# A change to a kernel

A Trainium2 kernel in raw Bass. Each change is traced through the code before it is run; then its result is given, and at the end why.

## The inputs

From the reference program:

~~~python
D_MODEL = 1024
BATCH = 1
SEQ = 256
DEPTH = 2
DEC_BATCH = 8
DEC_SEQ = 8
PAST_LEN = 1024
PAGE_SIZE = 128
HEAD_DIM = 64
N_MIX_HEADS = D_MODEL // HEAD_DIM
A_HEADS = 6
B_HEADS = 5
C_HEADS = N_MIX_HEADS - A_HEADS - B_HEADS
C_DK = 64
C_DV = HEAD_DIM
D_MIX = (A_HEADS + B_HEADS) * HEAD_DIM + C_HEADS * C_DV
D_FF = 2816
MOBA_BLOCK = 256
MOBA_TOPK = 3
MOBA_Q_BLOCK = 16
FOX_Q_BLOCK = 128
HGRN_CHUNK = 64
ROPE_THETA = 10000.0
FOX_BIAS_INIT = 2.0
EPS = 1e-6
NEG_BIG = -1e30
IN_SPLIT_SIZES = (A_HEADS * HEAD_DIM,) * 3 + (B_HEADS * HEAD_DIM,) * 3 + (B_HEADS,) + (C_HEADS * C_DK, C_HEADS * C_DK, C_HEADS * C_DV, C_HEADS * C_DV)
D_IN = sum(IN_SPLIT_SIZES)
kernel_name = 'hymba_moba_fox_hgrn2_macaron_step'
~~~

The reference program's inputs, by name, type and shape:

~~~text
x_prompt: float32 [1, 256, 1024]
x_sample: float32 [8, 8, 1024]
cache_moba_k: float32 [2, 80, 128, 6, 64]
cache_moba_v: float32 [2, 80, 128, 6, 64]
cache_fox_k: float32 [2, 80, 128, 5, 64]
cache_fox_v: float32 [2, 80, 128, 5, 64]
cache_fox_logf: float32 [2, 80, 128, 5]
state_hgrn: float32 [2, 8, 5, 64, 64]
page_table: int32 [8, 8]
norm_ffn1_g: float32 [2, 1024]
ffn1_w_gate: float32 [2, 1024, 2816]
ffn1_w_up: float32 [2, 1024, 2816]
ffn1_w_down: float32 [2, 2816, 1024]
norm_mix_g: float32 [2, 1024]
w_in: float32 [2, 1024, 3397]
fox_f_bias: float32 [2, 5]
hgrn_lb_logits: float32 [2, 320]
hgrn_norm_g: float32 [2, 64]
w_out: float32 [2, 1024, 1024]
norm_ffn2_g: float32 [2, 1024]
ffn2_w_gate: float32 [2, 1024, 2816]
ffn2_w_up: float32 [2, 1024, 2816]
ffn2_w_down: float32 [2, 2816, 1024]
norm_final_g: float32 [1024]
~~~

## The kernel

This version passes the check below. Parts that the changes do not touch are left out, as marked.

~~~python
import itertools
from contextlib import ExitStack
import numpy as np
import concourse.bass as bass
from concourse import mybir
F32 = mybir.dt.float32
F32R = mybir.dt.float32r
I32 = mybir.dt.int32
U32 = mybir.dt.uint32
ALU = mybir.AluOpType
ACT = mybir.ActivationFunctionType
AX = mybir.AxisListType
ds = bass.ds
D, SEQ, DEPTH, DB, DS = 1024, 256, 2, 8, 8
# ... lines 15 to 17 left out
NS = DB * DS
NT = SEQ + NS
KT_D = D // 128
FT = FF // 128
# ... lines 22 to 29 left out
ROWS = 112
LEVELS = 7
_THIRD = [0, 128, 192]
_col = {}
_c = 0
for _n, _w in (("qa", AW), ("ka", AW), ("va", AW), ("qf", BW), ("kf", BW), ("vf", BW), ("ff", BH),
               ("qc", BW), ("fc", BW), ("ic", BW), ("gc", BW)):
# ... lines 37 to 51 stand in the diff
              ("fox_k_prompt", "fox_k_sample", BW), ("fox_v_prompt", "fox_v_sample", BW))
KEY_OUTS, VALUE_OUTS = (0, 2), (1, 3)
ROW_GROUPS = ("ka", "kf", "va", "vf", "ic")
ROPED = [T["qa"] + j for j in range(3)] + [T["ka"] + j for j in range(3)]
HEADS = [(h // 2, h % 2) for h in range(AH + BH)]
HEADS5 = [(0, 0), (0, 1), (1, 0), (1, 1), (2, 1)]
ORD = [0, 2, 1, 3, 4]
HCOL = [0, 64, 128, 192, 320]
GU, DOWN, WIN, WOUT = FT // 2, 6, WIN_CHUNKS // 2, 4
OFF = {"ffn1": 0, "down1": GU, "win": GU + DOWN, "wout": GU + DOWN + WIN,
       "ffn2": GU + DOWN + WIN + WOUT, "down2": 2 * GU + DOWN + WIN + WOUT}
USES = 2 * GU + 2 * DOWN + WIN + WOUT
C, _w0 = {}, 0
for _n, _w in (("ident", 128), ("ones", 128), ("blk", 128), ("perm", 128), ("cos", NT), ("sin", NT),
# ... lines 66 to 68 left out
    C[_n] = (_w0, _w)
    _w0 += _w
NC_COLS = _w0
def constants():
# ... lines 73 to 115 left out
    for e, (g, at) in enumerate(((0, 0), (0, 8), (1, 0), (1, 8), (0, 16))):
        bsel[64 + e, g, at:at + DS] = 1.0
# ... lines 118 to 128 left out
    for L in range(DEPTH):
# ... lines 130 to 152 left out
UNIT = {name: n for n, name in enumerate(ring_units())}
# ... lines 154 to 156 left out
def ring_reads():
    reads, previous, done, last = {}, {}, {}, {}
    for name in ring_units():
        bank, act = ring_bank(*name), read_by_act(name)
        done[bank, act] = done.get((bank, act), 0) + 1
        reads[name] = done[bank, act]
# ... lines 163 to 166 left out
class Chain:
    def __init__(self, eng, sem):
        self.eng, self.sem, self.base, self.n = eng, sem, 0, 0
    def mark(self, ins):
        self.n += 1
        return ins.then_inc(self.sem, 1)
    def catch_up(self):
        self.eng.wait_ge(self.sem, self.base + self.n)
    def link(self, ins):
        self.mark(ins)
# ... lines 177 to 183 left out
def trunk(nc, a, outs):
    ctx = ExitStack()
    with ctx:
        def sb(name, shape, dt=F32, into=ctx):
            return into.enter_context(nc.sbuf_tensor(name, shape, dt))
        def sem(name):
            return ctx.enter_context(nc.semaphore(name))
# ... lines 191 to 205 left out
        rstd = sb("rstd", [128, NT])
# ... lines 207 to 210 left out
        raw = [sb(f"raw{s}", [128, 8, 256]) for s in range(2)]
# ... lines 212 to 215 left out
        with ExitStack() as r0:
            whi.append(sb("whi1", [128, 8, 256], F32R, r0))
            wlo.append(sb("wlo1", [128, 8, 256], F32R, r0))
# ... lines 219 to 227 left out
        P = sb("P", [128, 32 * NT + 64])
        pt = lambda n: P[:, n * NT:(n + 1) * NT]
# ... lines 230 to 257 left out
        mixed = P[:, T["va"] * NT:(T["va"] + 8) * NT].rearrange("p (j t) -> p j t", j=8)
# ... lines 259 to 268 left out
        spread_values = [x[0:NS, 0:512] for x in (b[0], P[:, T["qc"] * NT:], P[:, T["fc"] * NT:], b[3], b[2])]
        a_blocks = idle[:, 2352:2352 + CH * 256].rearrange("p (h t) -> p h t", h=CH)
        a_cross = idle[:, 0:CH * 128].rearrange("p (h t) -> p h t", h=CH)
        PS = ctx.enter_context(nc.psum_tensor("PS", [128, 8, 512], F32))
# ... lines 273 to 283 left out
        vector_step, scalar_step = sem("vector_step"), sem("scalar_step")
        raw_in = [sem(f"raw_in{s}") for s in range(2)]
        hi_done = [sem(f"hi_done{s}") for s in range(2)]
        split_done = [sem(f"split_done{s}") for s in range(2)]
        w_free = [sem(f"weights_free{s}") for s in range(2)]
        gate_ready, gate_scaled, silu_done, up_ready, up_used, h_done = (
            sem(n) for n in ("gate_ready", "gate_scaled", "silu_done", "up_ready", "up_used", "h_done"))
# ... lines 291 to 297 stand in the diff
        rows_turned, rows_copied_dve, rows_copied_act = sem("rows_turned"), sem("rows_copied_dve"), sem("rows_copied_act")
        prompt_scores_ready, prompt_probs_ready, prompt_probs_turned, prompt_probs_copied, prompt_out_ready, prompt_out_copied, prompt_max_ready, prompt_exp_ready, prompt_scores_read = (
            sem(n) for n in ("prompt_scores_ready", "prompt_probs_ready", "prompt_probs_turned", "prompt_probs_copied", "prompt_out_ready", "prompt_out_copied",
                             "prompt_max_ready", "prompt_exp_ready", "prompt_scores_read"))
        rec_own_sums_done = sem("rec_own_sums_done")
        rec_sigmoids_ready, rec_qk_ready, rec_logf_ready = (sem(n) for n in ("rec_sigmoids_ready", "rec_qk_ready", "rec_logf_ready"))
        decay_logs_ready, decays_ready, level_factors_ready, level_products_ready, level_products_taken, cross_products_copied = (sem(n) for n in ("decay_logs_ready", "decays_ready", "level_factors_ready", "level_products_ready", "level_products_taken", "cross_products_copied"))
# ... lines 305 to 335 left out
        def tile_done(eng, j, first_ready, n, s, use):
            if j == 0:
                eng.wait_ge(first_ready, n + 1)
            else:
                eng.wait_ge(w_free[s], use + 2)
# ... lines 341 to 343 left out
        def _(sp):
            def fill(s, use, parts):
                sp.wait_ge(split_done[s], use + 1)
                for n, (dst, src) in enumerate(parts):
                    ins = sp.dma_start(dst, src)
                    ins.then_inc(raw_in[s], 16 if len(parts) == 2 else 32)
            def gu_chunk(f, L, i):
                u = L * USES + OFF[f"ffn{f + 1}"] + i
                for s, w in ((0, wg[f]), (1, wu[f])):
                    fill(s, u, [(raw[s][:, :, :], gu_v(w)[:, ds(L * 8, 8), ds(i * 256, 256)])])
            def down_chunks(f, L):
                wdv = wd[f].rearrange("l (k p) n -> p (l k) n", p=128)
                with sp.Fori(0, 2) as m:
                    for n in range(6):
                        dp, kk = divmod(n, 3)
                        nk = 8 if kk < 2 else FT - 16
                        fill(n % 2, L * USES + OFF[f"down{f + 1}"] + m * 3 + n // 2,
                             [(raw[n % 2][:, 0:nk, :], wdv[:, ds(L * FT + kk * 8, nk), ds(m * 512 + dp * 256, 256)])])
            def wout_chunks(L, m):
                u = L * USES + OFF["wout"] + m
                rows = lambda r0, n: a["w_out"][ds(L, 1), r0:r0 + n, ds(m * 256, 256)]
                fill(0, u, [(raw[0][:, 0:5, :], rows(0, 640).rearrange("l (k p) n -> p (l k) n", p=128))])
                sp.wait_ge(split_done[1], u + 1)
                sp.dma_start(raw[1][0:64, 0, :], rows(640, 64).rearrange("l p n -> (l p) n")).then_inc(wout_in, 16)
                fill(1, u, [(raw[1][64:128, 0, :], rows(960, 64).rearrange("l p n -> (l p) n")),
                            (raw[1][:, 1:3, :], rows(704, 256).rearrange("l (k p) n -> p (l k) n", p=128))])
# ... lines 370 to 375 left out
            sp.dma_start(pages[:, :], a["page_table"].rearrange("(o b) n -> o (b n)", o=1)).then_inc(page_table_in, 16)
            sp.dma_start(K[:, 128:], a["consts"][:, 128:]).then_inc(tables_in, 16)
            sp.wait_ge(page_table_in, 16)
            for L in range(DEPTH):
                with sp.Fori(1, GU) as i:
                    gu_chunk(0, L, i)
                down_chunks(0, L)
# ... lines 383 to 391 stand in the diff
                    Q, s = L * DB + q, pg % 4
                    if q == 0 and pg < 4:
                        for w in range(2):
                            sp.wait_ge(split_done[w], L * USES + OFF["wout"] + 1)
                    else:
                        block, a_ = divmod(Q * NPG + pg - 4, 2)
                        sp.wait_ge(keys_turned, 3 * block + 2 + a_)
                    page = sp.value_load(pages[0:1, q * NPG + pg:q * NPG + pg + 1], min_val=0, max_val=NPOOL - 1)
                    sp.dma_start(key_pages[:, s, 0:AW], kmv[:, ds(page + L * NPOOL, 1), :].rearrange("p a c -> p (a c)")).then_inc(k_in[s], 16)
                    sp.dma_start(key_pages[:, s, AW:AW + BW], kfv[:, ds(page + L * NPOOL, 1), :].rearrange("p a c -> p (a c)")).then_inc(k_in[s], 16)
                def store_tokens(groups):
                    for g in groups:
                        op, os, w = TOKEN_OUTS[g]
                        pv = outs[op].rearrange("l b (n p) h d -> p (l b n) (h d)", p=128)
                        sv = outs[os].rearrange("l b t h d -> l (b t) (h d)")
# ... lines 407 to 413 stand in the diff
                                     ).then_inc(states_in, 16)
                sp.wait_ge(forget_copied, L + 1)
                sp.wait_ge(rows_copied_dve, L * 8 + 3)
                sp.wait_ge(rows_copied_act, L * 7 + 3)
                store_tokens(KEY_OUTS)
                sp.dma_start(outs["fox_logf_prompt"].rearrange("l b (n p) h -> p (l b n) h", p=128)[:, ds(L * 2, 2), :],
                             tokf[:, 0:2, :]).then_inc(out_tok, 16)
                sp.dma_start(outs["fox_logf_sample"].rearrange("l b t h -> l (b t) h")[ds(L, 1), :, :].rearrange("l t h -> (l t) h"),
# ... lines 422 to 427 left out
                for pg, g in zip((6, 7), VALUE_OUTS):
# ... lines 429 to 435 left out
                for j, (hs, p0) in enumerate(((0, 0), (2, 0), (4, 64))):
                    nh = 2 - p0 // 64
                    sp.dma_start(outs["hgrn_state_prompt"][ds(L, 1), 0, hs:hs + nh, :, :].rearrange("l h d e -> (l h d) e"),
                                 prompt_state[p0:128, j, :]).then_inc(out_st, 16)
                    sp.dma_start(outs["hgrn_state_sample"][ds(L, 1), :, hs:hs + nh, :, :].rearrange("l b h d e -> (l h d) b e"),
# ... lines 441 to 448 left out
                for s, w in ((0, wg[0]), (1, wu[0])):
                    fill(s, L * USES + USES, [(raw[s][:, :, :], gu_v(w)[:, ds(nl * 8, 8), 0:256])])
# ... lines 451 to 459 left out
            for s in range(2):
                sp.wait_ge(raw_in[s], 32 * (DEPTH * USES + 1))
        @block.gpsimd
        def _(pool):
# ... lines 464 to 474 left out
            for L in range(DEPTH):
# ... lines 476 to 481 left out
                    pg = 2 * (n % 2)
                    pool.tensor_copy(key_pages[:, pg:pg + 2, AW + BW:AW + BW + BH], past_of[:, L, q, 2 * n:2 * n + 2, :]).then_inc(past_in, 1)
                def load_values(q, half):
                    for pg in range(4 * half, 4 * half + 4):
                        pool.wait_ge(values_used, (L * DB + q) * NPG + pg + 1)
                        page = pool.value_load(pages[0:1, q * NPG + pg:q * NPG + pg + 1], min_val=0, max_val=NPOOL - 1)
                        pool.dma_start(value_pages[:, pg, 0:AW], vmv[:, ds(page + L * NPOOL, 1), :].rearrange("p a c -> p (a c)")).then_inc(v_in[pg], 16)
# ... lines 489 to 495 stand in the diff
                pool.memset(a_blocks[:, :, :], 0.0).then_inc(products_cleared, 1)
                add_past(2)
                for i in range(BLOCKS):
                    q, n = divmod(i, NBLK)
                    if i + 3 < BLOCKS:
                        add_past(i + 3)
                    if n >= 2 and q >= 1:
                        load_values(q, n - 2)
# ... lines 504 to 511 stand in the diff
                ch.link(act.activation(junk[:, :], cst("eps"), ACT.Sqrt))
                act.wait_ge(ms_ready, w + 1)
                act.activation(rstd[:, :], PS[:, 7, 0:NT], ACT.Sqrt, bias=cst("eps"), scale=1.0 / D).then_inc(rms_ready, 1)
            def split_x(w, dst, k):
                if w == 0:
                    act.wait_ge(x_ready, k + 1)
                else:
# ... lines 519 to 523 left out
            def gate_up(f, L, i):
                u = L * USES + OFF[f"ffn{f + 1}"] + i
                n = L * 2 * FT + f * FT + i * 2
                silu(n, 0)
                hi(0, u + 1)
                silu(n + 1, 1)
            def ffn(f, L, after):
                w0 = L * 3 + 2 * f
                u0 = L * USES + OFF[f"ffn{f + 1}"]
                hi(1, u0)
                norm(w0)
                hi(0, u0 + 1)
                for j in range(2):
                    silu(L * 2 * FT + f * FT + j, j)
                with act.Fori(1, GU) as i:
                    hi(1, u0 + i)
                    gate_up(f, L, i)
                u0 = L * USES + OFF[f"down{f + 1}"]
                for n in range(12):
                    hi((n + 1) % 2, u0 + (n + 1) // 2)
                    if n % 3 == 2 and after is not None:
# ... lines 545 to 547 left out
            with nc.allow_non_contiguous_dma(reason="small parameters"):
                for l in range(DEPTH):
                    for w, name in enumerate(("norm_ffn1_g", "norm_mix_g", "norm_ffn2_g")):
# ... lines 551 to 553 left out
                for l in range(DEPTH):
                    for j in range(3):
                        act.dma_start(lbt[:, l, j:j + 1], a["hgrn_lb_logits"][l, _THIRD[j]:_THIRD[j] + 128].rearrange("(p o) -> p o", o=1)).then_inc(small_in, 16)
# ... lines 557 to 563 left out
            hi(0, 0)
# ... lines 565 to 568 left out
            for L in range(DEPTH):
                ffn(0, L, xh)
                hi(1, L * USES + OFF["win"])
                norm(L * 3 + 1)
                def copy_rows(m):
                    g, tt = divmod(m, 3)
                    r = 128 if tt < 2 else NS
# ... lines 576 to 585 stand in the diff
                        act.activation(tmp[2][0:BH, :], tmp[1][0:BH, :], ACT.Exp, scale=-1.0).then_inc(z_exp, 1)
                        act.wait_ge(z_ready, L * 2 + 2)
                        act.activation(tmp[1][0:BH, :], tmp[2][0:BH, :], ACT.Ln).then_inc(z_exp, 1)
                    if c == 10:
                        copy_rows(1)
# ... lines 591 to 614 stand in the diff
                def copy_keys(i, u):
                    bank = ring_bank(L, "keys", i, u)
                    act.wait_ge(keys_turned, (L * BLOCKS + i) * 3 + u + 1)
                    if L * BLOCKS + i >= 2:
                        act.wait_ge(block_scores_done, L * BLOCKS + i - 1)
                    act.activation(keys_t[i % 2][:, 4 * u:4 * u + 4, :], PS[:, bank, :].rearrange("p (j c) -> p j c", j=4), ACT.Copy).then_inc(read_act[bank], 1)
                def block_exp(i):
# ... lines 622 to 736 left out
                hi(0, L * USES + OFF["wout"], 5)
                act.wait_ge(outputs_copied, (L + 1) * DB)
                act.activation(oh[:, :, SEQ:NT], mixed[:, :, SEQ:NT], ACT.Copy).then_inc(out_hi_ready, 1)
                for p in range(4):
                    u = L * USES + OFF["wout"] + p
                    act.wait_ge(wout_in, 16 * (L * 4 + p + 1))
                    hi(1, u, 3)
                    hi(0, u + 1, 5 if p < 3 else 8)
# ... lines 745 to 749 left out
        def _(dve):
# ... lines 751 to 755 left out
            def lo(s, use, nk=8, w=256):
                dve.wait_ge(hi_done[s], use + 1)
                dve.tensor_tensor(wlo[s][:, 0:nk, 0:w], raw[s][:, 0:nk, 0:w], whi[s][:, 0:nk, 0:w].bitcast(F32), ALU.subtract).then_inc(split_done[s], 1)
            def norm(w):
                dve.wait_ge(rms_ready, w + 1)
                dve.reciprocal(rstd[:, :], rstd[:, :]).then_inc(rstd_ready, 1)
            def low(w, k, hs, ls):
                dve.wait_ge(xh_ready, w * KT_D + k + 1)
                dve.scalar_tensor_tensor(ls[:, k, :], xt(k), gains[:, w * 8 + k:w * 8 + k + 1], hs[:, k, :].bitcast(F32),
                                         ALU.mult, ALU.subtract).then_inc(xl_ready, 1)
            def square(k):
                link(dve.tensor_tensor(tmp[2][:, :], xt(k), xt(k), ALU.mult))
                link(dve.tensor_tensor(sqsum[:, :], sqsum[:, :], tmp[2][:, :], ALU.add))
            def accumulate(w, p, scale, s, use, after):
                for j in range(2):
                    k = 2 * p + j
                    tile_done(dve, j, acc_ready, (w - 1) * 4 + p, s, use)
                    dve.scalar_tensor_tensor(xt(k), PS[:, 4 + k % 4, 0:NT], scale, xt(k), ALU.mult, ALU.add).then_inc(acc_used, 1)
# ... lines 774 to 776 left out
                    if after is not None:
                        low(w, k, *after)
                    if j == 1:
                        square(k)
            def ffn(f, L, after):
                w0 = L * 3 + 2 * f
                u0 = L * USES + OFF[f"ffn{f + 1}"]
                def gate(i, j):
                    tile_done(dve, j, gate_ready, L * 2 * GU + f * GU + i, 0, u0 + i)
                    dve.tensor_tensor(tmp[j][:, :], PS[:, j, 0:NT], rstd[:, :], ALU.mult).then_inc(gate_scaled, 1)
                def up(i, j):
# ... lines 788 to 790 left out
                    dve.tensor_tensor(tmp[2 + j][:, :], tmp[j][:, :], PS[:, 2 + j, 0:NT], ALU.mult).then_inc(up_used, 1)
                    dve.wait_ge(up_used, n + 3)
                    hs, ls = hh[:, ds(i * 2 + j, 1), :], hl[:, ds(i * 2 + j, 1), :]
                    t = tmp[2 + j][:, :].rearrange("p (o t) -> p o t", o=1)
                    link(dve.tensor_tensor(tmp[2 + j][:, :], tmp[2 + j][:, :], rstd[:, :], ALU.mult))
                    link(dve.tensor_scalar(hs, t, 1.0, None, ALU.mult))
# ... lines 797 to 818 left out
                u0 = L * USES + OFF[f"down{f + 1}"]
# ... lines 820 to 824 left out
            for s, n in ((split_done[0], 1), (split_done[1], 1), (w_free[0], 1), (w_free[1], 1), (gate_scaled, 2), (up_used, 2), (acc_used, 4),
                         (win_used, 4), (values_used, NPG)):
# ... lines 827 to 846 left out
            for k in range(KT_D):
                low(0, k, xh, xl)
# ... lines 849 to 877 left out
            for L in range(DEPTH):
                ffn(0, L, (xh, xl))
                lo(1, L * USES + OFF["win"])
# ... lines 881 to 883 left out
                def rope(n):
# ... lines 885 to 887 left out
                    link(dve.scalar_tensor_tensor(t1[:, :], pt(ROPED[n]), sc, cst("cos"), ALU.mult, ALU.mult))
                    link(dve.scalar_tensor_tensor(t2[:, :], PS[:, 4 + n % 2, 0:NT], sc, cst("sin"), ALU.mult, ALU.mult))
                    dve.tensor_tensor(pt(ROPED[n]), t1[:, :], t2[:, :], ALU.add).then_inc(roped, 1)
                z, e1, e2 = (tmp[j][0:BH, :] for j in range(3))
                def forget_logits():
                    dve.wait_ge(roped, L * 6 + 6)
                    link(dve.tensor_scalar(z, pt(T["ff"])[0:BH, :], fb[:, L:L + 1], None, ALU.add))
                    dve.scalar_tensor_tensor(e1, z, -1.0, z, ALU.mult, ALU.max).then_inc(z_ready, 1)
# ... lines 896 to 898 left out
                def forget_logs():
                    dve.wait_ge(z_exp, L * 2 + 2)
                    link(dve.scalar_tensor_tensor(pt(T["ff"])[0:BH, :], z, 0.0, e1, ALU.min, ALU.subtract))
                    dve.tensor_tensor_scan(ncn[:, 0:NT], cst("reset")[0:BH, :], pt(T["ff"])[0:BH, :], 0.0, ALU.mult, ALU.subtract).then_inc(lf_ready, 1)
                def copy_rows(m):
                    g, tt = divmod(m, 3)
                    r = 128 if tt < 2 else NS
                    dve.wait_ge(rows_turned, L * 15 + m + 1)
                    dve.tensor_copy(tok(tt)[0:r, ROW_AT[g]:ROW_AT[g] + 384], PS[0:r, 6, 0:384]).then_inc(rows_copied_dve, 1)
# ... lines 908 to 922 left out
                def decode_queries():
# ... lines 924 to 927 left out
                    turned = lambda r, j0, at: qz[r, :, j0, at:at + DS].rearrange("p b j t -> p j b t")
# ... lines 929 to 950 left out
                q3, g3, k3 = p3(T["qc"]), p3(T["gc"]), p3(T["fc"])
                def rec_queries():
                    dve.wait_ge(rec_sigmoids_ready, L * 3 + 1)
                    ch.mark(dve.tensor_tensor(q3, q3, V(1), ALU.mult))
                def rec_gates():
                    dve.wait_ge(rec_sigmoids_ready, L * 3 + 3)
                    link(dve.tensor_tensor(g3, g3, V(2), ALU.mult))
                def rec_keys(j):
                    dve.wait_ge(rec_logf_ready, L * 3 + 3)
                    t = pt(T["fc"] + j)
                    ch.mark(dve.tensor_scalar(t, t, lbt[:, L, 3 + j:4 + j], None, ALU.mult))
                    ch.mark(dve.tensor_tensor_scan(V(2)[:, j, :], cst("reset"), V(0)[:, j, :], 0.0, ALU.mult, ALU.add))
                def projected(t):
                    c, j = divmod(t, 2)
                    u = L * USES + OFF["win"] + c // 2
                    if t == WIN_TILES - 1:
# ... lines 967 to 973 stand in the diff
                        later_pages()
                    if t == 7 and L == 0:
                        past_sums()
                    if t == 11 and L == 0:
                        lower_bounds()
                    if 9 <= t < 15:
                        rope(t - 9)
# ... lines 981 to 984 left out
                    if t == 17:
                        forget_logs()
                        copy_rows(0)
                    if t == 18:
                        copy_rows(2)
                        decode_queries()
                    if t == 19:
                        copy_rows(4)
                        new_mask()
                    if t == 20:
# ... lines 995 to 1028 stand in the diff
                    if L * BLOCKS + i >= 2:
                        dve.wait_ge(block_scores_done, L * BLOCKS + i - 1)
                    dve.tensor_copy(keys_t[i % 2][:, 4 * u:4 * u + 4, :], PS[:, bank, :].rearrange("p (j c) -> p j c", j=4)).then_inc(read_dve[bank], 1)
                copy_rows(12)
                copy_keys(0, 1)
                copy_rows(14)
                rec_keys(2)
                ch.mark(dve.memset(a_samples[:, :, :], 0.0))
# ... lines 1037 to 1044 left out
                def gates(q):
# ... lines 1046 to 1048 left out
                    link(dve.scalar_tensor_tensor(gate_sums[:, 2, :], gate_sums[:, 0, :], gate_sums[:, 1, 0:1], cst("place")[0:64, :], ALU.is_equal, ALU.mult))
                    link(dve.tensor_reduce(gate_sums[:, 3, 0:1], gate_sums[:, 2, :], AX.X, ALU.max))
                    link(dve.tensor_scalar(gate_bias[0:64, 0:NBLK], gate_sums[:, 2, :], gate_sums[:, 3, 0:1], NEG, ALU.is_equal, ALU.mult))
                    link(dve.tensor_tensor(masked_max[:, :], gate_bias[:, :], minus_max[:, q, :], ALU.subtract))
                    dve.tensor_reduce(row_stats[:, 0:1], masked_max[:, :], AX.X, ALU.max, negate=True).then_inc(row_max_ready, 1)
                def norms(q):
# ... lines 1055 to 1057 left out
                    link(dve.tensor_tensor(exp_sums[:, q, :], exp_sums[:, q, :], factors[:, :], ALU.mult))
# ... lines 1059 to 1070 left out
                def scale_outputs(q):
# ... lines 1072 to 1076 left out
                    dve.tensor_scalar(out_rows, PS[0:ROWS, bank, 0:256], row_stats[:, 1:2], None, ALU.mult).then_inc(read_dve[bank], 1)
                def copy_outputs(q):
                    bank = ring_bank(L, "out", q)
                    dve.wait_ge(outputs_turned, L * DB + q + 1)
                    cols = slice(SEQ + DS * q, SEQ + DS * q + DS)
                    half = slice(0, 64), slice(64, 128)
                    every = lambda r, c, n, w: PS[r, bank, c:c + n * w].rearrange("p (j c) -> p j c", c=w)[:, :, 0:DS]
                    ch.mark(dve.tensor_copy(mixed[half[0], 1:5, cols], every(half[0], 0, 4, 32)))
                    ch.mark(dve.tensor_copy(mixed[half[1], 1:5, cols], every(half[1], 8, 4, 32)))
                    ch.mark(dve.tensor_copy(mixed[half[0], 0:6:5, cols], every(half[0], ROWS + 16, 2, 64)))
                    dve.tensor_copy(mixed[half[1], 0, cols], PS[half[1], bank, ROWS + 48:ROWS + 56]).then_inc(read_dve[bank], 1)
# ... lines 1088 to 1101 left out
                def prompt_norm(n):
# ... lines 1103 to 1106 left out
                    dve.tensor_scalar(c[:, 0:128], c[:, 0:128], x[:, 0:1], None, ALU.mult).then_inc(prompt_probs_ready, 1)
                    dve.tensor_scalar(c[:, 128:384], c[:, 128:384], x[:, 1:2], None, ALU.mult).then_inc(prompt_probs_ready, 1)
# ... lines 1109 to 1136 left out
                def take(n):
# ... lines 1138 to 1142 left out
                    for hf, (a0, a1) in enumerate(((0, 2), (2, 5))):
# ... lines 1144 to 1165 left out
                def level_factors(l):
                    h, (dv, cv, qv, kv, gv) = level_views(l)
                    dve.wait_ge(decays_ready, L * 19 + 2 * l + 2)
                    ch.mark(dve.tensor_tensor(gv[..., h:2 * h], dv[..., h:2 * h], qv[..., h:2 * h], ALU.mult))
                    ch.mark(dve.tensor_tensor(gv[..., 0:h], dv[..., 0:h], kv[..., 0:h], ALU.mult))
# ... lines 1171 to 1178 left out
                def end_keys():
                    dve.wait_ge(decays_ready, L * 19 + 17)
                    link(dve.tensor_tensor(q_decayed[:, :, :], q_decayed[:, :, :], q3[:, :, SEQ:NT], ALU.mult))
                    dve.wait_ge(decays_ready, L * 19 + 19)
                    link(dve.tensor_tensor(V(1), V(3), k3, ALU.mult))
# ... lines 1184 to 1190 left out
                def spread():
                    dve.wait_ge(level_products_ready, L * 9 + 9)
                    for e in range(CH):
                        dve.tensor_tensor(spread_values[e].rearrange("p (b e) -> p b e", b=DB),
                                          toks[0:NS, 4 * 384 + HCOL[e]:4 * 384 + HCOL[e] + 64].rearrange("p (o e) -> p o e", o=1).to_broadcast([NS, DB, 64]),
                                          cst("seqof")[0:NS, :].rearrange("p (b o) -> p b o", o=1).to_broadcast([NS, DB, 64]),
                                          ALU.mult).then_inc(spread_values_ready, 1)
                def copy_prompt_state():
# ... lines 1199 to 1206 left out
                    for j in range(3):
                        r, n = (slice(0, 128), 128) if j < 2 else (slice(64, 128), 64)
                        ch.mark(dve.tensor_tensor(states[r, j, :, :], states[r, j, :, :],
                                                  state_decay[r, j, :].rearrange("p (b o) -> p b o", o=1).to_broadcast([n, DB, 64]), ALU.mult))
# ... lines 1211 to 1220 left out
                def rec_outputs():
                    dve.wait_ge(rec_rstd_ready, L + 1)
                    for j in range(3):
                        ch.mark(dve.scalar_tensor_tensor(V(4)[:, j, :], PS[:, 5 + j, 0:NT], gh[:, L:L + 1], V(3)[:, j, :], ALU.mult, ALU.mult))
                    ch.catch_up()
                    ch.mark(dve.tensor_tensor(mixed[:, 6:8, :], V(4)[:, 0:2, :], g3[:, 0:2, :], ALU.mult))
                    dve.tensor_tensor(mixed[64:128, 5, :], V(4)[64:128, 2, :], g3[64:128, 2, :], ALU.mult).then_inc(rec_out_done, 1)
# ... lines 1228 to 1289 left out
                lo(0, L * USES + OFF["wout"], 5)
# ... lines 1291 to 1294 left out
                for p in range(4):
                    u = L * USES + OFF["wout"] + p
# ... lines 1297 to 1303 left out
            for k in range(KT_D):
                ins = dve.scalar_tensor_tensor(xt(k), xt(k), gains[:, DEPTH * 24 + k:DEPTH * 24 + k + 1], rstd[:, :], ALU.mult, ALU.mult)
                ins.then_inc(y_scaled, 1)
# ... lines 1307 to 1312 left out
        def _(te):
            ident = cst("ident")
            def dense(out, wslot, cols, rhs, ktiles, start, stop, x_ready=None):
                hs, ls = rhs
                last = None
                for n, (kt, at, r) in enumerate(ktiles):
                    if x_ready is not None:
                        te.wait_ge(x_ready[0], x_ready[1] + n + 1)
                    for m, (w, x) in enumerate(((whi, hs), (wlo, hs), (whi, ls))):
                        last = te.matmul(out, w[wslot][r, kt, cols], x[r, at, :],
# ... lines 1323 to 1328 left out
            def chunk(s, use):
                te.wait_ge(split_done[s], use + 2)
            def ffn(f, L):
# ... lines 1332 to 1334 left out
                u0 = L * USES + OFF[f"ffn{f + 1}"]
# ... lines 1336 to 1351 left out
                u0 = L * USES + OFF[f"down{f + 1}"]
                with te.Fori(0, 2) as m:
                    for n in range(6):
# ... lines 1355 to 1359 left out
                        for j in range(2):
# ... lines 1361 to 1366 left out
                            elif kk == 2:
# ... lines 1368 to 1384 left out
                        last = te.transpose(PS[:, 4 + l, h * G:(h + 1) * G], past_logf[l].rearrange("p (k h) -> p h k", h=BH)[:, h, :], ident[0:G, 0:G])
                    last.then_inc(past_logf_turned, 1)
            def sum_past():
                te.wait_ge(later_pages_ready, 1)
                for l in range(DEPTH):
                    te.matmul(PS[:, 6 + l, 0:320], cst("later"), tok(0)[:, l * 320:(l + 1) * 320], start=True, stop=False)
                    te.matmul(PS[:, 6 + l, 0:320], cst("ones"), tok(1)[:, l * 320:(l + 1) * 320], start=False, stop=True).then_inc(past_sums_ready, 1)
# ... lines 1392 to 1399 stand in the diff
                def turn_rows(m):
                    g, tt = divmod(m, 3)
                    t0 = T[ROW_GROUPS[g]]
# ... lines 1403 to 1409 stand in the diff
                    r = 128 if tt < 2 else NS
                    for j in range(3):
                        at = (t0 + j) * NT + tt * 128
                        last = te.transpose(PS[0:r, 6 + m % 2, 128 * j:128 * j + 128], P[:, at:at + r], ident)
                    last.then_inc(rows_turned, 1)
                def turn_forget():
                    te.wait_ge(lf_ready, L + 1)
                    te.wait_ge(roped, L * 6 + 6)
                    settle(te)
                    for tt in range(3):
                        at, r = T["ff"] * NT + tt * 128, 128 if tt < 2 else NS
                        te.transpose(PS[0:r, 5, 8 * tt:8 * tt + BH], P[0:BH, at:at + r], ident[0:BH, 0:BH])
                    te.transpose(PS[0:NS, 5, 24:24 + BH], ncn[:, SEQ:NT], ident[0:BH, 0:BH]).then_inc(forget_turned, 1)
                def new_scores():
# ... lines 1424 to 1426 left out
                    new_keys = lambda pr: pt(T["ka"] + pr)[:, SEQ:NT]
# ... lines 1428 to 1431 left out
                    te.matmul(PS[0:NS, 5, 128:192], new_keys(5)[0:64], qz[0:64, :, 5, 16:24], start=True, stop=True).then_inc(new_scores_ready, 1)
                def turn_new_scores():
                    te.wait_ge(new_scores_masked, L + 1)
                    for b_ in range(DB):
                        last = te.transpose(PS[0:ROWS, 4, 64 * b_:64 * b_ + 64], newb[:, b_, :], ident[0:NS, 0:NS])
                    last.then_inc(new_scores_turned, 1)
                for t in range(WIN_TILES):
# ... lines 1439 to 1445 stand in the diff
                    if t == 0:
                        norm(L * 3 + 1)
                    if t == 3 and L == 0:
                        turn_past()
                    if t == 7 and L == 0:
                        sum_past()
                    if 9 <= t < 15:
                        rotate(t - 9)
                    if 17 <= t < 20:
                        turn_rows(2 * t - 34)
                        turn_rows(2 * t - 33)
                    if t == 20:
# ... lines 1458 to 1476 stand in the diff
                    settle(te)
                    return ring_bank(*name)
                def turn_keys(i, u):
                    q, n = divmod(i, NBLK)
                    bank = ring(L, "keys", i, u)
                    for j in range(4):
                        a_, pr = divmod(4 * u + j, 6)
# ... lines 1484 to 1490 left out
                turn_rows(12)
                turn_rows(13)
                for u in range(3):
                    turn_keys(0, u)
                turn_rows(14)
                def block_scores(i):
# ... lines 1497 to 1503 left out
                    o = [PS[32 * g:32 * g + w, 3 + n % 2, 256 * (n // 2):256 * (n // 2) + 256] for g, w in enumerate(GROUP_ROWS)]
                    k = keys_t[i % 2][:, :, :].rearrange("p (a j) c -> p j a c", a=2)
                    for m in range(2):
                        for g, w in enumerate(GROUP_ROWS):
# ... lines 1508 to 1521 left out
                def values(q):
# ... lines 1523 to 1526 left out
                    groups = [slice(32 * g, 32 * g + w) for g, w in enumerate(GROUP_ROWS)]
                    for pg in range(NPG):
                        te.wait_ge(v_in[pg], Q * 32 + 32)
                        for g, c in enumerate(GROUP_PAIR):
                            te.matmul(PS[groups[g], bank, 0:128], weight_cols[:, pg, groups[g]], value_pages[:, pg, c:c + 128], start=pg == 0, stop=False, skip_group_check=True)
                        for g, (c, to) in enumerate(GROUP_REST):
# ... lines 1533 to 1535 left out
                    for g, c in enumerate(GROUP_PAIR):
                        te.matmul(PS[groups[g], bank, 0:128], weight_cols[0:NS, NPG, groups[g]], new_value(c)[:, 0:128], start=False, stop=True, skip_group_check=True)
                    for g, (c, to) in enumerate(GROUP_REST):
# ... lines 1539 to 1546 left out
                def prompt_scores(h):
                    hf = h % 2
                    r = slice(64 * hf, 64 * hf + 64)
                    qt, kt = pt(T["qa"] + h // 2), pt(T["ka"] + h // 2)
# ... lines 1551 to 1582 left out
                def products(n):
# ... lines 1584 to 1593 left out
                    for at, h in enumerate(ORD):
                        j, hf = HEADS5[h]
                        r = slice(64 * hf, 64 * hf + 64)
                        a0 = at - 2 * hf
                        if n == 0:
                            kk, qq = pt(T["fc"] + j)[r, :], pt(T["qc"] + j)[r, :]
                            for t in range(2):
                                c = 256 * (at % 2) + 128 * t
                                jobs[hf].append((PS[:, 5 + at // 2, c:c + 128], kk[:, 128 * t:128 * t + 128], qq[:, 128 * t:128 * t + 128]))
                            o = PS[0:NS, 7, 256 + NS * a0:256 + NS * a0 + NS] if hf else PS[0:NS, bank, NS * a0:NS * a0 + NS]
                            jobs[hf].append((o, kk[:, SEQ:NT], qq[:, SEQ:NT]))
                            continue
                        kq = V_(4 if n % 2 == 1 else 0, j)[r, :]
                        if n == 8:
                            jobs[hf].append((PS[:, 5 + hf, 128 * a0:128 * a0 + 128], kq[:, 0:128], kq[:, 128:256]))
# ... lines 1609 to 1611 left out
                        for t in range(2):
                            c = 128 * a0 + 64 * t
                            jobs[hf].append((PS[:, 5 + hf, c:c + 64], kq[:, 128 * t:128 * t + 128], late(kq[:, 128 * t:128 * t + 128])))
                        if n < 4:
                            c = 2 * w // 2 + 32 * a0
                            jobs[hf].append((PS[0:NS, 5 + hf, c:c + 32], kq[:, SEQ:NT], late(kq[:, SEQ:NT])))
                    for pair in itertools.zip_longest(*jobs):
                        for job in pair:
                            if job is not None:
# ... lines 1621 to 1632 left out
                def rec_own_sums():
# ... lines 1634 to 1636 left out
                    for j in range(3):
                        pair = [(PS[64 * hf:64 * hf + 64, 5 + j, :], ORD.index(h), 4 * 384 + 128 * j + 64 * hf) for jj, hf, h in VH if jj == j]
                        for o, at, c in pair:
                            te.matmul(o[:, 0:128], tok(0)[:, c:c + 64], a_blocks[:, at, 0:128], start=True, stop=True)
                        for o, at, c in pair:
                            te.matmul(o[:, 128:256], tok(0)[:, c:c + 64], a_cross[:, at, :], start=True, stop=False)
                        for o, at, c in pair:
                            te.matmul(o[:, 128:256], tok(1)[:, c:c + 64], a_blocks[:, at, 128:256], start=False, stop=True)
                        for o, at, c in pair:
                            last = te.matmul(o[:, 256:320], toks[0:NS, c:c + 64], a_samples[:, at, :], start=True, stop=False, skip_group_check=True)
# ... lines 1647 to 1657 left out
                def prompt_states():
# ... lines 1659 to 1661 left out
                    for e, (j, hf) in enumerate(HEADS5):
# ... lines 1663 to 1667 left out
                def state_products():
                    te.wait_ge(*was_read(L, "end_keys", 2))
                    te.wait_ge(spread_values_ready, L * CH + CH)
                    for j in range(3):
                        bank = ring(L, "states", j)
                        for e, (je, hf) in enumerate(HEADS5):
# ... lines 1674 to 1721 left out
                with te.Fori(0, 2) as m:
                    for dp in range(2):
                        for s in range(2):
                            chunk(s, L * USES + OFF["wout"] + m * 2 + dp)
# ... lines 1726 to 1729 left out
                            for j in range(2):
# ... lines 1731 to 1735 left out
                                elif s == 1:
# ... lines 1737 to 1740 left out
            for n in range(6):
                tt, hf = divmod(n, 2)
                for k in range(4):
                    at = (4 * hf + k) * NT + tt * 128
                    last = te.transpose(PS[:, n, 128 * k:128 * k + 128], X[:, at:at + 128], ident)
# ... lines 1746 to 1756 left out
def kernel(**inputs):
# ... lines 1758 to 1768 left out
    return tuple(r.results[0]["out_" + n] for n, _ in OUTS)
~~~

## The check

Each version is built for the chip and then run in the instruction-level simulator with its race detector on. The run must end, and the outputs must be finite and agree with the reference within bounds. A version can fail by a data race, a semaphore race, a deadlock, NaN or inf, wrong values, a read of memory that it has not written, or a refusal by the build. The simulator fills memory that was never written with NaN and refuses most reads of bytes that still belong to an earlier tile.

## Change 1, to the kernel above

~~~diff
--- before.py
+++ after.py
@@ -37,15 +37,16 @@
     _col[_n] = _c
     _c += _w
 D_IN = _c
-TILES, T = [], {}
-for _n in ("qa", "qf", "ka", "kf", "ff", "qc", "fc", "gc", "va", "vf", "ic"):
-    T[_n] = len(TILES)
-    if _n == "ff":
-        TILES += [_col[_n]]
-    elif _n in ("qa", "ka", "va", "qf", "kf", "vf"):
-        TILES += [_col[_n] + 128 * j for j in range(3)]
-    else:
-        TILES += [_col[_n] + _THIRD[j] for j in range(3)]
+T = {_n: _j for _j, _n in zip((0, 3, 6, 9, 12, 13, 16, 19, 22, 25, 28), ("qa", "qf", "ka", "kf", "ff", "qc", "fc", "gc", "va", "vf", "ic"))}
+def _whole(n, *js):
+    return [((_col[n] + 128 * j,), (T[n] + j,)) for j in js]
+def _shared(low, high, at=256):
+    return [((_col[low] + at, _col[high] + 256), (T[low] + at // 128, T[high] + 2))]
+TILES = (_whole("qa", 0, 1, 2) + _whole("qf", 0, 1) + _shared("qf", "qc") + _whole("ka", 0, 1, 2) + _whole("kf", 0, 1) + _shared("kf", "fc") +
+         _shared("ff", "gc", 0) + _whole("qc", 0, 1) + _whole("fc", 0, 1) + _whole("gc", 0, 1) +
+         _whole("va", 0, 1, 2) + _whole("vf", 0, 1) + _shared("vf", "ic") + _whole("ic", 0, 1))
+SHARED_TILES = [_t for _t, (_cols, _) in enumerate(TILES) if len(_cols) == 2]
+PROJECTED = {_n: 1 + max(_t for _t, (_, _to) in enumerate(TILES) for _s in _to if T[_n] <= _s < T[_n] + (1 if _n == "ff" else 3)) for _n in T}
 WIN_TILES = len(TILES)
 WIN_CHUNKS = (WIN_TILES + 1) // 2
 TOKEN_OUTS = (("moba_k_prompt", "moba_k_sample", AW), ("moba_v_prompt", "moba_v_sample", AW),
@@ -291,7 +292,7 @@
         acc_ready, acc_used = sem("acc_ready"), sem("acc_used")
         ms_ready, sqsum_ready, rstd_ready, x_ready, y_scaled, xh_ready, xl_ready, rms_ready = (
             sem(n) for n in ("ms_ready", "sqsum_ready", "rstd_ready", "x_ready", "y_scaled", "xh_ready", "xl_ready", "rms_ready"))
-        win_ready, win_used = sem("win_ready"), sem("win_used")
+        win_ready, win_used, second_half_in = sem("win_ready"), sem("win_used"), sem("second_half_in")
         rot_ready, roped = sem("rot_ready"), sem("roped")
         qf_scaled = sem("qf_scaled")
         z_ready, z_exp, lf_ready = sem("z_ready"), sem("z_ln"), sem("lf_ready")
@@ -383,9 +384,16 @@
                 winv = a["w_in"].rearrange("l (k p) n -> p (l k) n", p=128)
                 for c in range(WIN_CHUNKS):
                     s = c % 2
-                    fill(s, L * USES + OFF["win"] + c // 2,
-                         [(raw[s][:, :, 128 * j:128 * j + 128],
-                           winv[:, ds(L * 8, 8), TILES[2 * c + j]:TILES[2 * c + j] + 128]) for j in range(min(2, WIN_TILES - 2 * c))])
+                    parts, second = [], None
+                    for j in range(min(2, WIN_TILES - 2 * c)):
+                        cols, _ = TILES[2 * c + j]
+                        w = 128 // len(cols)
+                        parts.append((raw[s][:, :, 128 * j:128 * j + w], winv[:, ds(L * 8, 8), cols[0]:cols[0] + w]))
+                        if len(cols) == 2:
+                            second = raw[s][:, :, 128 * j + 64:128 * j + 128], winv[:, ds(L * 8, 8), cols[1]:cols[1] + 64]
+                    fill(s, L * USES + OFF["win"] + c // 2, parts)
+                    if second is not None:
+                        sp.dma_start(*second).then_inc(second_half_in, 16)
                 kmv = a["cache_moba_k"].rearrange("l n p h d -> p (l n) (h d)")
                 kfv = a["cache_fox_k"].rearrange("l n p h d -> p (l n) (h d)")
                 def key_page(q, pg):
@@ -407,7 +415,7 @@
                         sp.dma_start(pv[:, ds(L * 2, 2), :], tokp[:, 0:2, g * 384:g * 384 + w]).then_inc(out_tok, 16)
                         sp.dma_start(sv[ds(L, 1), :, :].rearrange("l t c -> (l t) c"), toks[0:NS, g * 384:g * 384 + w]).then_inc(out_tok, 16)
                 def load_states():
-                    sp.wait_ge(win_used, L * 32 + 36)
+                    sp.wait_ge(win_used, L * (WIN_TILES + 1) + WIN_TILES + 5)
                     for j, hs in enumerate((0, 2, 3)):
                         sp.dma_start(states[:, j, :, :],
                                      a["state_hgrn"][ds(L, 1), :, hs:hs + 2, :, :].rearrange("l b h d e -> (l h d) b e")
@@ -489,7 +497,7 @@
                         pool.dma_start(value_pages[:, pg, AW:AW + BW], vfv[:, ds(page + L * NPOOL, 1), :].rearrange("p a c -> p (a c)")).then_inc(v_in[pg], 16)
                 add_past(0)
                 add_past(1)
-                pool.wait_ge(win_used, L * 32 + 36)
+                pool.wait_ge(win_used, L * (WIN_TILES + 1) + WIN_TILES + 5)
                 settle(pool)
                 load_values(0, 0)
                 load_values(0, 1)
@@ -504,8 +512,10 @@
         @block.scalar
         def _(act):
             ch = Chain(act, scalar_step)
-            def hi(s, use, nk=8, w=256):
+            def hi(s, use, nk=8, w=256, halves=0):
                 act.wait_ge(raw_in[s], (use + 1) * 32)
+                if halves:
+                    act.wait_ge(second_half_in, halves * 16)
                 act.wait_ge(w_free[s], use + 1)
                 act.activation(whi[s][:, 0:nk, 0:w], raw[s][:, 0:nk, 0:w], ACT.Copy).then_inc(hi_done[s], 1)
             def norm(w):
@@ -576,10 +586,12 @@
                     act.wait_ge(rows_turned, L * 15 + m + 1)
                     act.activation(tok(tt)[0:r, ROW_AT[g]:ROW_AT[g] + 384], PS[0:r, 7, 0:384], ACT.Copy).then_inc(rows_copied_act, 1)
                 of = lambda n: b[n][:, :].rearrange("p (j t) -> p j t", j=3)
+                done = lambda n: L * (WIN_TILES + 1) + 4 + PROJECTED[n]
                 for c in range(2, WIN_CHUNKS):
-                    hi(c % 2, L * USES + OFF["win"] + c // 2, 8, 256 if c < WIN_CHUNKS - 1 else 128)
+                    hi(c % 2, L * USES + OFF["win"] + c // 2, 8, 256 if c < WIN_CHUNKS - 1 else 128,
+                       sum(t < 2 * c + 2 for t in SHARED_TILES) + L * len(SHARED_TILES) if any(t // 2 == c for t in SHARED_TILES) else 0)
                     if c == 7:
-                        act.wait_ge(win_used, L * 32 + 4 + 6)
+                        act.wait_ge(win_used, done("qf"))
                         act.activation(p3(T["qf"]), p3(T["qf"]), ACT.Copy, scale=SCALE).then_inc(qf_scaled, 1)
                     if c == 9:
                         act.wait_ge(z_ready, L * 2 + 1)
@@ -591,24 +603,23 @@
                         copy_rows(3)
                     if c == 11:
                         copy_rows(5)
-                        act.wait_ge(win_used, L * 32 + 4 + 16)
+                        act.wait_ge(win_used, done("qc"))
                         act.activation(of(1), p3(T["qc"]), ACT.Sigmoid).then_inc(rec_sigmoids_ready, 1)
                     if c == 12:
                         if L == 0:
                             act.wait_ge(lb_diff, 1)
                             act.activation(lbt[:, 1, 0:3], lbt[:, 1, 0:3], ACT.Sigmoid).then_inc(lb_sig, 1)
-                        act.wait_ge(win_used, L * 32 + 4 + 19)
+                        act.wait_ge(win_used, done("fc"))
                         ch.link(act.activation(of(3), p3(T["fc"]), ACT.Sigmoid))
                         act.activation(p3(T["fc"]), p3(T["fc"]), ACT.Sigmoid, scale=-1.0).then_inc(rec_sigmoids_ready, 1)
-                        act.wait_ge(win_used, L * 32 + 4 + 22)
+                        act.wait_ge(win_used, done("gc"))
                         act.activation(of(2), p3(T["gc"]), ACT.Sigmoid).then_inc(rec_sigmoids_ready, 1)
                     if c == 13:
+                        copy_rows(7)
                         act.wait_ge(lower_bounds_ready, 1)
                         for j in range(3):
                             act.activation(b[0][:, j * NT:(j + 1) * NT], b[3][:, j * NT:(j + 1) * NT], ACT.Ln,
                                            bias=lbt[:, L, j:j + 1], scale=lbt[:, L, 3 + j:4 + j]).then_inc(rec_logf_ready, 1)
-                    if c == 14:
-                        copy_rows(7)
                 copy_rows(9)
                 copy_rows(11)
                 copy_rows(13)
@@ -967,7 +978,10 @@
                         dve.wait_ge(w_free[c % 2], u + 2)
                     else:
                         tile_done(dve, j, win_ready, L * (WIN_CHUNKS - 1) + c, c % 2, u)
-                    dve.tensor_tensor(pt(t), PS[:, t % 4, 0:NT], rstd[:, :], ALU.mult).then_inc(win_used, 1)
+                    slots = TILES[t][1]
+                    for at in slots:
+                        ins = dve.tensor_tensor(pt(at), PS[:, t % 4, 0:NT], rstd[:, :], ALU.mult)
+                    ins.then_inc(win_used, 1)
                 for t in range(WIN_TILES):
                     projected(t)
                     if t == 3 and L == 0:
@@ -995,34 +1009,30 @@
                         copy_forget()
                     if t == 21:
                         new_forget()
+                        rec_queries()
                     if t == 22:
                         mask_new_scores()
                     if t == 23:
+                        copy_rows(6)
                         if L == 0:
                             dve.wait_ge(lb_sig, 1)
                             link(dve.tensor_scalar(lbt[:, :, 3:6], lbt[:, :, 0:3], -1.0, 1.0, ALU.mult, ALU.add))
                             give(lower_bounds_ready)
-                        rec_queries()
                     if t == 24:
+                        copy_rows(8)
                         copy_new_scores()
                     if t == 25:
                         rec_gates()
-                    if t == 26:
-                        copy_rows(6)
+                        copy_rows(10)
                         rec_keys(0)
-                    if t == 27:
-                        copy_rows(8)
                     if t % 2 == 1 and t // 2 + 2 < WIN_CHUNKS:
                         c = t // 2 + 2
                         lo(c % 2, L * USES + OFF["win"] + c // 2, 8, 256 if c < WIN_CHUNKS - 1 else 128)
-                    if t == 27:
+                    if t == 23:
                         link(dve.memset(key_pages[:, :, AW + BW:], 0.0))
                         give(pads_cleared)
-                    if t == 28:
-                        copy_rows(10)
-                    if t == 29:
-                        rec_keys(1)
                 give(win_used)
+                rec_keys(1)
                 def copy_keys(i, u):
                     bank = ring_bank(L, "keys", i, u)
                     dve.wait_ge(keys_turned, (L * BLOCKS + i) * 3 + u + 1)
@@ -1392,8 +1402,9 @@
             te.wait_ge(tables_in, 16)
             for L in range(DEPTH):
                 ffn(0, L)
+                done = lambda n: L * (WIN_TILES + 1) + 4 + PROJECTED[n]
                 def rotate(n):
-                    te.wait_ge(win_used, L * 32 + 4 + ROPED[n] + 1)
+                    te.wait_ge(win_used, done("qa" if n < 3 else "ka"))
                     if n >= 2:
                         te.wait_ge(roped, L * 6 + n - 1)
                     te.matmul(PS[:, 4 + n % 2, 0:NT], cst("perm"), pt(ROPED[n]), start=True, stop=True).then_inc(rot_ready, 1)
@@ -1403,7 +1414,7 @@
                     if g == 0:
                         te.wait_ge(roped, L * 6 + 6)
                     else:
-                        te.wait_ge(win_used, L * 32 + 4 + t0 + 3)
+                        te.wait_ge(win_used, done(ROW_GROUPS[g]))
                     if m >= 2:
                         te.wait_ge(rows_copied_act if m % 2 else rows_copied_dve, L * (7 if m % 2 else 8) + m // 2)
                     settle(te)
@@ -1439,7 +1450,7 @@
                     c, j = divmod(t, 2)
                     if j == 0:
                         chunk(c % 2, L * USES + OFF["win"] + c // 2)
-                    te.wait_ge(win_used, L * 32 + t + 1)
+                    te.wait_ge(win_used, L * (WIN_TILES + 1) + t + 1)
                     dense(PS[:, t % 4, 0:NT], c % 2, slice(128 * j, 128 * j + 128), (xh, xl),
                           [(k, k, ALLR) for k in range(KT_D)], True, True,
                           (xl_ready, (L * 3 + 1) * KT_D) if t == 0 else None).then_inc(w_free[c % 2] if j or t == WIN_TILES - 1 else win_ready, 1)
@@ -1458,19 +1469,17 @@
                         turn_forget()
                     if t == 22:
                         new_scores()
+                    if t == 23:
+                        turn_rows(6)
+                        turn_rows(7)
                     if t == 24:
                         turn_new_scores()
-                    if t == 26:
-                        turn_rows(6)
-                        turn_rows(7)
-                    if t == 27:
                         turn_rows(8)
-                    if t == 28:
+                    if t == 25:
                         turn_rows(9)
                         turn_rows(10)
-                    if t == 29:
-                        turn_rows(11)
-                te.wait_ge(win_used, L * 32 + 36)
+                turn_rows(11)
+                te.wait_ge(win_used, L * (WIN_TILES + 1) + WIN_TILES + 5)
                 def ring(*name):
                     if PREVIOUS[name]:
                         te.wait_ge(*was_read(*PREVIOUS[name]))
~~~

### Trace

1. The hunks, in order:
   - Tables: `T` becomes explicit, `TILES` becomes (columns, slots) pairs, and `SHARED_TILES` and `PROJECTED` are new. Slots of `P` and chunk counts are touched.
   - A new semaphore `second_half_in`.
   - SP fill of `raw[s]`: a shared tile is loaded as two 64-column DMAs, the second one counted on `second_half_in`.
   - `load_states` and Pool: the `win_used` constants.
   - ACT `hi`: a `halves` wait. `done(n)` replaces constants and `copy_rows(7)` moves to c == 13.
   - DVE `projected`: one or two writes per tile. Row copies, `rec_queries`, `rec_keys` and the `key_pages` memset move.
   - TE: `done(...)` in `rotate` and `turn_rows`, the `win_used` stride, and an earlier `turn_rows` schedule over PSUM banks 6 and 7.

2. Tile list by hand: qa 0-2, qf 3-4, qf/qc 5, ka 6-8, kf 9-10, kf/fc 11, ff/gc 12, qc 13-14, fc 15-16, gc 17-18, va 19-21, vf 22-23, vf/ic 24, ic 25-26. So `WIN_TILES` = 27, `WIN_CHUNKS` = 14 and `SHARED_TILES` = [5, 11, 12, 24]. The old list had 31 tiles and 16 chunks. `T` gives the same slots as before: 0, 3, 6, 9, 12, 13, 16, 19, 22, 25, 28. `PROJECTED`: qa 3, qf 6, ka 9, kf 12, ff 13, qc 15, fc 17, gc 19, va 22, vf 25, ic 27.

3. Do the `win_used` constants agree? The seed is 4 and each layer adds 27 increments plus `give(win_used)`, so 28 = `WIN_TILES + 1`. The end value of layer 0 is 32 = `WIN_TILES + 5`, as 36 was 31 + 5. TE waits for `L*28 + t + 1`, which is the evacuation of tile t-4, the previous holder of bank `t % 4`. `win_ready` gains 13 per layer, and DVE uses `L * (WIN_CHUNKS - 1) + c`. These close.

4. Does the doubled write leave the right halves? Slot `T["qf"]+2` gets qf head 4 in partitions 0-63, and slot `T["qc"]+2` gets qc head 4 in 64-127. `HEADS5` takes head 4 as `(2, 1)`, the high half, and `HCOL` reads column 320. `tokp[..., g*384 : +w]` with w = 320 takes the low half of the kf and vf third tiles. ff is read as `[0:BH]`. The other half of each such slot is finite and the printed stores skip it (`prompt_state[p0:128, ...]` with p0 = 64). This closes for the printed readers.

5. Only the second write carries `.then_inc(win_used, 1)`. The Trainium skill's PSUM page states that the VectorE queue is strict FIFO, and both writes read the one bank before the increment. The writes go to different slots. No failure is shown here.

6. Shared slots are now filled early: 15 at t = 5, 18 at t = 11, 21 at t = 12, 30 at t = 24. Whether scratch aliases them at that moment rests on left-out lines (230 to 257), so nothing is claimed.

7. Does `raw_in` still sum to 32 per use? `parts` has two entries in chunks 0 to 12, giving 16 + 16. Chunk 13 has one entry, giving 32. The second half is issued after `fill`, so after `sp.wait_ge(split_done[s], use + 1)`, and the slot is free. `hi` also needs `second_half_in` before it reads those 64 columns. Closed for `raw_in`.

8. Now `second_half_in`. Shared tiles fall in chunks 2, 5, 6 and 12. The thresholds from `sum(t < 2*c + 2 ...)` in layer 0 are 16, 32, 48 and 64, and layer 1 adds 64. The counts are exact. The question is whether two of these DMAs can be in flight together on this one semaphore.
   - Chunk 2 to chunk 5: chunk 5's fill waits for `split_done[1]` from chunk 3's `lo`. DVE issues that at t = 3, after chunk 2's `lo`, which waited for `hi_done`, and `hi` waited for 16. Ordered.
   - Chunk 6 to chunk 12: chunk 12's fill waits for chunk 10's `lo`, later than chunk 6's. Ordered. Chunk 12 of layer 0 and chunk 2 of layer 1 are ordered likewise.
   - Chunk 5 to chunk 6: chunk 5 uses slot 1 and chunk 6 uses slot 0. Chunk 6's fill waits only for `split_done[0]`, raised by chunk 4's `lo` at t = 5. Chunk 5's `lo` comes at t = 7. Chunk 4's `lo` needs `hi(4)` only, and ACT reaches chunk 5's wait after it.

9. Following step 8: SP issues chunk 5's second half, then may issue chunk 6's second half as soon as chunk 4 is split. No wait lies between them on chunk 5's landing. ACT at c = 5 runs `act.wait_ge(second_half_in, 2 * 16)`. The value is 16 from chunk 2, plus any mix of increments from chunks 5 and 6. For instance 16 + 10 + 6 meets 32 while six engine shares of chunk 5's half are still missing.

10. Could the same SP queue order them? The Trainium skill's DMA page says that HWDGE completion is not FIFO per issuing engine, and that two DMAs in flight sharing one semaphore let a wait pass before the earlier one lands; it asks for one semaphore per in-flight slot. Could the `raw_in[1]` wait help? It counts the two first-part DMAs and not the second half. The suspicion stands: a wait that different increments can meet. `wout_in` shows the contrast: each reuse is preceded by `sp.wait_ge(split_done[1], u + 1)`, whereas `second_half_in` alternates slots at chunks 5 and 6.

11. Does a deadlock come earlier? TE at t = 23 runs `turn_rows(6)` and `turn_rows(7)`, needing tile 21 projected, three DVE copies (0, 2, 4 at t = 17, 18, 19) and three ACT copies (1, 3, 5 by c = 11). DVE's `copy_rows(6)` at t = 23 follows TE's step. `turn_rows(8)` at t = 24 needs `copy_rows(6)`. `turn_rows(9)` at t = 25 needs tile 24 and ACT's `copy_rows(7)` at c = 13, which waits only for TE t = 23. `turn_rows(10)` needs `copy_rows(8)`. `turn_rows(11)` after the loop needs `copy_rows(9)`, after ACT's loop. No cycle.

12. Remaining moves: `rec_queries` at t = 21 waits for ACT c = 11, whose `copy_rows(5)` follows TE t = 19. `lb_sig` is given at c = 12, ahead of DVE t = 23, and `lower_bounds_ready` then feeds c = 13. `rec_keys(0)` at t = 25 waits for the three Ln results and follows `rec_gates`, which reads `V(2)` first. The memset of `key_pages` at t = 23 sits after chunk 13's `lo`, the last, as t = 27 sat after chunk 15's. All close.

13. Weighing: the counts, slots and row schedule hold. The fault met first is the ambiguous wait on `second_half_in` at chunk 5 of layer 0. It is unordered on every schedule, whether or not stale columns are actually read in a given run; the stale read would be its consequence. The forecast is that the race detector reports a semaphore race. The remaining doubt is whether the detector accepts timing-ordered DMAs of one queue.

Verdict before the run: it fails with a semaphore race (chance of passing: 17 in 100).

### Result

The version failed with a semaphore race.

~~~text
SemaphoreRace: Activation (I-6252) waits for semaphore $144 second_half_in >= 32, which can be met by SP (I-150) (incremented it to 32) and also by SP (I-154) (incremented it to 48): on hardware the wait may pass after either.
~~~

## Trying a fix

Steps 8 to 10 found this. Activation's wait I-6252 for `second_half_in` $144 >= 32 is chunk 5's; SP I-150, reaching 32, is its half, and SP I-154, reaching 48, is chunk 6's. Each raw slot needs its own semaphore and its own count.

~~~diff
--- before.py
+++ after.py
@@ -293,5 +293,6 @@
         ms_ready, sqsum_ready, rstd_ready, x_ready, y_scaled, xh_ready, xl_ready, rms_ready = (
             sem(n) for n in ("ms_ready", "sqsum_ready", "rstd_ready", "x_ready", "y_scaled", "xh_ready", "xl_ready", "rms_ready"))
-        win_ready, win_used, second_half_in = sem("win_ready"), sem("win_used"), sem("second_half_in")
+        win_ready, win_used = sem("win_ready"), sem("win_used")
+        second_half_in = [sem(f"second_half_in{s}") for s in range(2)]
         rot_ready, roped = sem("rot_ready"), sem("roped")
         qf_scaled = sem("qf_scaled")
@@ -394,5 +395,5 @@
                     fill(s, L * USES + OFF["win"] + c // 2, parts)
                     if second is not None:
-                        sp.dma_start(*second).then_inc(second_half_in, 16)
+                        sp.dma_start(*second).then_inc(second_half_in[s], 16)
                 kmv = a["cache_moba_k"].rearrange("l n p h d -> p (l n) (h d)")
                 kfv = a["cache_fox_k"].rearrange("l n p h d -> p (l n) (h d)")
@@ -516,5 +517,5 @@
                 act.wait_ge(raw_in[s], (use + 1) * 32)
                 if halves:
-                    act.wait_ge(second_half_in, halves * 16)
+                    act.wait_ge(second_half_in[s], halves * 16)
                 act.wait_ge(w_free[s], use + 1)
                 act.activation(whi[s][:, 0:nk, 0:w], raw[s][:, 0:nk, 0:w], ACT.Copy).then_inc(hi_done[s], 1)
@@ -590,5 +591,5 @@
                 for c in range(2, WIN_CHUNKS):
                     hi(c % 2, L * USES + OFF["win"] + c // 2, 8, 256 if c < WIN_CHUNKS - 1 else 128,
-                       sum(t < 2 * c + 2 for t in SHARED_TILES) + L * len(SHARED_TILES) if any(t // 2 == c for t in SHARED_TILES) else 0)
+                       sum((t // 2 - c) % 2 == 0 and t // 2 <= c for t in SHARED_TILES) + L * sum((t // 2 - c) % 2 == 0 for t in SHARED_TILES) if any(t // 2 == c for t in SHARED_TILES) else 0)
                     if c == 7:
                         act.wait_ge(win_used, done("qf"))
~~~

Slot 0 serves chunks 2, 6 and 12 with waits for 16, 32, 48, then 64, 80, 96; slot 1 serves chunk 5 with 16, then 32. Every later half on one semaphore is issued after a split that follows the earlier wait. One more semaphore is needed. A second fault may have been hidden: the uncounted first write in `projected`, or scratch in left-out lines under the slots now filled early. The semaphore race itself should be gone. Chance of passing: 72 in 100.

The patched version passed the check.

The run confirms that one semaphore per slot, with per-slot counts, ends the reported race and uncovers no second failure in the check; the patched version was not run on a chip. This cures the fault, adds no order between loads and keeps the change whole, for one more semaphore. Another place to mend is SP, with a wait for chunk 5's half before chunk 6's, which would give up their overlap.

## Why change 1 failed

The rule that decides is behind the message: an increment that a `>=` wait does not count, but that can meet it in place of one that the wait counts, must be ordered after the wait, or after the increments that the wait counts. Chunk 6's increment was ordered after neither chunk 5's wait nor chunk 5's increment. The Trainium skill's DMA page gives the hardware ground: DMAs in flight on one semaphore mix their engine increments. Before the change every `win` load was counted on `raw_in[s]`, per slot, and `sp.wait_ge(split_done[s], use + 1)` kept a slot's next load behind the earlier wait. A chip could read stale columns of `raw[1]`, by the skill's account; not run.

The trace in hindsight. The forecast was right, and steps 8 and 9 decided it; both hold. The result settles the doubt in step 13: the detector does not accept these DMAs as ordered by being issued on one queue. Step 6 left open what rests on left-out lines, and step 4 closed only for printed readers; the patched version keeps the tile table and the doubled write, so the check at least finds no fault there.

To carry over. When a change adds a DMA semaphore to loads that alternate between buffer slots, check for each pair of successive increments whether the later load is issued only after the earlier one's wait, or only after the earlier load has landed; a slot's own reuse wait need not order its load against one in the other slot.
